# A change to a kernel

A Trainium2 kernel in Tile for eight cores. Each change is traced through the code before it is run; then its result is given, and at the end why.

## The inputs

From the reference program:

~~~python
D_MODEL = 1024
BATCH = 1
SEQ = 2048
DEPTH = 1
GRID_W = 64
HEAD_DIM = 64
ATTN_WIDTH = D_MODEL // 2
N_HEADS = ATTN_WIDTH // HEAD_DIM
N_KV_HEADS = max(1, N_HEADS // 4)
KV_WIDTH = N_KV_HEADS * HEAD_DIM
CONV_CH = D_MODEL - ATTN_WIDTH
CONV_GROUPS = 8
CONV_GROUP_DIM = CONV_CH // CONV_GROUPS
MIX_WIDTH = ATTN_WIDTH + CONV_CH
IN_COLS = ATTN_WIDTH + 2 * KV_WIDTH + 2 * CONV_CH
CONV_WIDTH = 31
FFN_CONV_WIDTH = 3
D_FF = (11 * D_MODEL // 4 + 127) // 128 * 128
ROPE_THETA = 10000.0
ROPE_FREQS = HEAD_DIM // 4
Q_BLOCK = 128
EPS = 1e-6
ALPHA = (2.0 * DEPTH) ** 0.25
BETA = (8.0 * DEPTH) ** -0.25
kernel_name = "hybrid_attn_conformer_convffn_deepnorm_adaln"
_first_inputs = setup_float32
_narrow_inputs = setup_float32
~~~

The reference program's inputs, by name, type and shape, before any split over the cores:

~~~text
x: bfloat16 [1, 2048, 1024]
c: bfloat16 [1, 1024]
w_ada: bfloat16 [1, 1024, 6144]
b_ada: bfloat16 [1, 6144]
w_in: bfloat16 [1, 1024, 1792]
q_norm_g: bfloat16 [1, 64]
k_norm_g: bfloat16 [1, 64]
conv_dw_w: bfloat16 [1, 31, 512]
conv_dw_b: bfloat16 [1, 512]
conv_ln_g: bfloat16 [1, 512]
conv_ln_b: bfloat16 [1, 512]
w_conv_pw2: bfloat16 [1, 512, 512]
attn_out_g: bfloat16 [1, 8, 64]
conv_out_g: bfloat16 [1, 8, 64]
w_o: bfloat16 [1, 1024, 1024]
ln1_g: bfloat16 [1, 1024]
ln1_b: bfloat16 [1, 1024]
w_up: bfloat16 [1, 1024, 5632]
ffn_dw_w: bfloat16 [1, 3, 5632]
ffn_dw_b: bfloat16 [1, 5632]
w_down: bfloat16 [1, 2816, 1024]
ln2_g: bfloat16 [1, 1024]
ln2_b: bfloat16 [1, 1024]
~~~

## The kernel

This version passes the check below. Parts that the changes do not touch are left out, as marked.

~~~python
from contextlib import ExitStack
import numpy as np
import concourse.bass as bass
import concourse.tile as tile
from concourse import libnrt, mybir
f32 = mybir.dt.float32
f32r = mybir.dt.float32r
bf = mybir.dt.bfloat16
AF = mybir.ActivationFunctionType
ALU = mybir.AluOpType
AX = mybir.AxisListType
PSUM = bass.MemoryType.PSUM
# ... lines 13 to 18 left out
def _tables():
    s = 2048
    inv = (10000.0 ** (-np.arange(16, dtype=np.float32) / np.float32(16))).astype(np.float32)
    t = np.arange(s)
    ar = (t // 64).astype(np.float32)[:, None] * inv
    ac = (t % 64).astype(np.float32)[:, None] * inv
    ang = np.concatenate([ar, ar, ac, ac], 1)
    ang = np.concatenate([ang, ang], 1).T
    cs = np.stack([np.cos(ang), np.sin(ang)], 1).astype(np.float32)
    rt = np.zeros((128, 128), np.float32)
    for b in range(0, 128, 32):
        for d in range(16):
            rt[b + 16 + d, b + d] = -1.0
            rt[b + d, b + 16 + d] = 1.0
    bo = np.zeros((128, 128), np.float32)
    bo[:64, :64] = 1 / 64
    bo[64:, 64:] = 1 / 64
    mk = np.ones((8, 128, 2), np.float32)
    mk[0, :, 0] = 0
    mk[7, :, 1] = 0
    id32 = np.tile(np.eye(32, dtype=np.float32), (4, 1))
    neg = np.zeros((128, 2), np.float32)
    neg[64, 0] = neg[0, 1] = -1.0
    consts = np.concatenate([np.eye(128, dtype=np.float32), rt, bo, id32, neg], 1)
    return np.ascontiguousarray(cs), np.ascontiguousarray(consts), mk
def weave(main, side, lo=0, hi=None):
    n = len(main) if hi is None else hi
    done = 0
    for i, step in enumerate(main):
        step()
        want = len(side) if i >= n - 1 else max(0, (i + 1 - lo)) * len(side) // max(1, n - lo)
        while done < want:
            side[done]()
            done += 1
    for k in range(done, len(side)):
        side[k]()
def kernel(tc, ins, outs):
    nc = tc.nc
    out = outs[0]
    PE, DVE, ACT, POOL, SP = nc.tensor, nc.vector, nc.scalar, nc.gpsimd, nc.sync
    pid = nc.partition_id()
    cs_np, const_np, mk_np = _tables()
    cs_d = nc.inline_tensor(cs_np)
    const_d = nc.inline_tensor(const_np)
    mk_d = nc.inline_tensor(mk_np)
    x = ins["x"][0]
    w_in = ins["w_in"][0].rearrange("(k p) n -> p k n", p=128)
    es = ExitStack()
    pool = lambda name, **kw: es.enter_context(tc.tile_pool(name=name, **kw))
    P = pool("pers", bufs=1)
    WU = pool("wup", bufs=3)
    W = pool("work", bufs=2)
    DR = es.enter_context(tc.tile_pool(name="dram", bufs=1, space=bass.MemoryType.DRAM))
    PS = ExitStack()
    ps = PS.enter_context(tc.tile_pool(name="ps1", bufs=1, space=PSUM))
    T = lambda shape, dt, name: P.tile(shape, dt, name=name)
    ring = {"b": ["s0", "s1", "s2"], "m": ["m0", "m1", "m2"], "x": ["x0"], "f": ["m0", "m1", "m2", "x0"], "pv": ["pv"]}
    def pt_(kind, name, shape, dt=f32):
        tag = ring[kind].pop(0)
        ring[kind].append(tag)
        return ps.tile(list(shape), dt, name=name, tag=tag, bufs=1)
    def pb(name, shape=(128, 512), dt=f32):
        return pt_("b", name, shape, dt)
    def px(name, shape=(128, 512), dt=f32):
        return pt_("x", name, shape, dt)
    MAN = ExitStack()
    MAN.enter_context(tc.manual_schedule(engines={mybir.EngineType.PE, mybir.EngineType.DVE, mybir.EngineType.Activation,
                                                  mybir.EngineType.Pool, mybir.EngineType.SP}))
    E1 = ExitStack()
    e1 = E1.enter_context(tc.tile_pool(name="e1", bufs=1, side="right"))
    E0 = ExitStack()
    e0 = E0.enter_context(tc.tile_pool(name="e0", bufs=1, side="right"))
    AT = ExitStack()
    at = AT.enter_context(tc.tile_pool(name="at", bufs=1))
    A_ = lambda shape, dt, name: at.tile(shape, dt, name=name)
    cc_t = T([128, 1], bf, "c_sb")
    SP.dma_start(out=cc_t[:], in_=ins["c"].rearrange("o p -> p o"))
    xo = T([128, 2, 1024], bf, "xo")
    wada = e0.tile([128, 2048], bf, name="wada")
    for t in range(2):
        SP.dma_start(out=xo[:, t, :], in_=x[bass.ds(pid * 256 + t * 128, 128), :])
    SP.dma_start(out=wada[:], in_=ins["w_ada"][0][:, 0:2048])
# ... lines 101 to 120 stand in the diff
    onet = T([128, 1], f32, "onet")
    DVE.memset(onet[:], 1.0)
    nhalf = T([128, 8], f32, "nhalf")
    POOL.memset(nhalf[:], -0.5)
    EG = T([128, 10, 16], bf, "EG")
    POOL.memset(EG[:], 0.0)
    ones512b = T([128, 128], bf, "ones512b")
    DVE.memset(ones512b[:], 1 / 512)
    vown = A_([128, 2, 2, 65], bf, "vown")
    DVE.memset(vown[:, :, :, 64:65], 1.0)
    mpad = A_([128, 2, 4, 65], f32r, "mpad")
    DVE.memset(mpad[:].bitcast(f32), 0.0)
    mB = A_([128, 2, 4], f32r, "mB")
    se = T([128, 1], f32, "se")
    DVE.tensor_scalar(se[:], cc_t[:], -43.0, None, op0=ALU.max)
    ACT.activation(se[:], se[:], AF.Exp, scale=-1.0)
    DVE.tensor_scalar(se[:], se[:], 1.0, None, op0=ALU.add)
    sr = T([128, 1], f32, "sr")
    DVE.reciprocal(sr[:], se[:])
    sc = T([128, 1], f32, "sc")
    DVE.tensor_tensor(sc[:], cc_t[:], sr[:], op=ALU.mult)
    shl = T([128, 2], bf, "shl")
    DVE.tensor_copy(shl[:, 0:1], sc[:])
    DVE.tensor_tensor(shl[:, 1:2], sc[:], shl[:, 0:1], op=ALU.subtract)
    KA = A_([128, 8, 256], f32r, "KA")
    KB = A_([128, 8, 256], f32r, "KB")
    qa = A_([128, 4, 256], f32r, "qa")
# ... lines 148 to 156 stand in the diff
        ve = W.tile([128, 1], f32, name="ve", bufs=3)
        rs = W.tile([128, 1], f32, name="rs", bufs=3)
        DVE.tensor_scalar(ve[0:rows, :], mv[0:rows, 1:2], EPS, None, op0=ALU.add)
        POOL.tensor_tensor(rs[0:rows, :], ve[0:rows, :], nhalf[0:rows, 0:1], op=ALU.pow)
        return mv, rs
    def stats_b(mv, rs, rows=128):
        nb = W.tile([128, 1], f32, name="nb", bufs=3)
        DVE.scalar_tensor_tensor(nb[0:rows, :], mv[0:rows, 0:1], -1.0, rs[0:rows, :], op0=ALU.mult, op1=ALU.mult)
        return nb
    def bn(st, src, h, rows=128):
        DVE.bn_stats(st[0:rows, h, :], src[:, h * 512:h * 512 + 512])
    new_st = lambda: W.tile([128, 2, 6], f32, name="st6", bufs=3)
    mod = T([128, 48], f32, "mod")
    mod1 = T([128, 16], f32, "mod1")
    vec = T([128, nrow1], f32, "vec")
    identb = T([128, 128], bf, "identb")
    def mod_mm(lo, hi, wsrc):
        n = hi - lo
        pm = (pb if lo == 0 else px)("pmod")
        for m in range(n):
            PE.matmul(pm[:, 2 * m:2 * m + 2], lhsT=wsrc[:, m * 128:m * 128 + 128], rhs=shl[:], start=True, stop=True)
        part = T([128, n], f32, f"part{lo}")
        DVE.tensor_reduce(part[:], pm[:, 0:2 * n].rearrange("p (m t) -> p m t", t=2), axis=AX.X, op=ALU.add)
        return part
    def mod_gather(lo, hi, part):
        allp = T([128, 8, hi - lo], f32, f"allp{lo}")
        with tc.collective(replica_groups=G8, shared_outs=[allp[:]], sems=1) as cc:
            cc.remote_dma_broadcast_einops(allp[:], part[:], remote_sem=cc.sems[0], repeat="R p f -> S p R f")
            cc.wait_inc(cc.sems[0], 16, acquire=[allp[:]])
        return allp
    def mod_sum(lo, hi, allp):
        DVE.tensor_reduce(mod[:, lo:hi], allp[:].rearrange("p r m -> p m r"), axis=AX.X, op=ALU.add)
        DVE.tensor_tensor(mod[:, lo:hi], mod[:, lo:hi], vec[:, lo:hi], op=ALU.add)
    xn = e0.tile([128, 2, 1024], f32r, name="xn")
    st0, st1 = new_st(), new_st()
    bn(st0, xo[:, 0, :], 0)
    bn(st0, xo[:, 0, :], 1)
    m0 = stats_a(st0)
    bn(st1, xo[:, 1, :], 0)
    nb0 = stats_b(*m0)
    ACT.activation(xn[:, 0, :], xo[:, 0, :], AF.Identity, bias=nb0[:], scale=m0[1][:])
    bn(st1, xo[:, 1, :], 1)
    m1_ = stats_a(st1)
# ... lines 200 to 246 stand in the diff
    u16 = e1.tile([128, 8, 288], bf, name="u16")
    pqk = pb("pq")
    for i, d in enumerate((0, 4, 1, 5, 2, 6, 3, 7)):
        pt = ptm[d // 2][:, d % 2, :]
        if d < 4:
            ACT.activation(u32[:, d, :], pt, AF.Identity, bias=mod[:, d:d + 1], scale=mod1[:, d:d + 1])
        else:
            DVE.tensor_scalar(u32[:, d, :], pt, mod1[:, d:d + 1], mod[:, d:d + 1], op0=ALU.mult, op1=ALU.add)
        PE.matmul(pqk[:, 0:256], lhsT=wqk[:, d, 512:640], rhs=u32[:, d, :], start=i == 0, stop=i == 7)
# ... lines 256 to 261 stand in the diff
        ACT.activation(sq[:, 0:n], pq[:, 0:n], AF.Square)
        og = off[gname]
        if n == 256:
            DVE.tensor_scalar(qg[:, 0:n], pq[:, 0:n], vec[:, og:og + 1], None, op0=ALU.mult)
# ... lines 266 to 276 stand in the diff
        if last:
            ACT.preload_act_table_set("exp_and_others")
        nt = n // 256
        v3 = lambda ap: ap[:, 0:n].rearrange("p (j t) -> p j t", t=256)
        cosb = cs[:, 0:1, :].to_broadcast([128, nt, 256])
        sinb = cs[:, 1:2, :].to_broadcast([128, nt, 256])
        t1 = qw.tile([128, 512], f32, name="t1", bufs=1)
        t2 = qw.tile([128, 512], f32, name="t2", bufs=1)
        (DVE if n == 256 else POOL).tensor_tensor(v3(t1), v3(qg[:].bitcast(f32)), cosb, op=ALU.mult)
# ... lines 286 to 329 stand in the diff
        DVE.tensor_copy(vown[:, :, :, 0:64], pvv[:])
# ... lines 331 to 339 stand in the diff
        if ch < 3:
            POOL.tensor_copy(wt[:, 0, :, 0:1], VA[:, 0, 0, 0, 0:1].unsqueeze(1).to_broadcast([128, 2, 1]))
        for vg in range(2):
            SP.dma_start(out=wt[:, :, vg, :], in_=wup[:, :, vg * 2816 + ch * 256:vg * 2816 + ch * 256 + 256])
        return wt
    wadb = wqb[:].rearrange("p k n -> p (k n)")
# ... lines 346 to 379 stand in the diff
        js = slice(jp * 2, jp * 2 + 2)
        m4 = W.tile([128, 2, 2, 4], f32, name="m4")
        def step(ji, ch):
            j = jp * 2 + ji
            mxs = [pt_("m", "mx", [128, 512]) for _ in range(2)]
            PE.matmul(mxs[0][:], lhsT=qa[0:64, j, qs],
                      rhs=KA[0:64, ch * 2:ch * 2 + 2, :].rearrange("p r t -> p (r t)"), start=True, stop=True)
            PE.matmul(mxs[1][:], lhsT=qb[64:128, j, qs],
                      rhs=KB[64:128, ch * 2:ch * 2 + 2, :].rearrange("p r t -> p (r t)"), start=True, stop=True)
            for kv in range(2):
                DVE.tensor_reduce(m4[:, ji, kv, ch:ch + 1], mxs[kv][:], axis=AX.X, op=ALU.max)
            if ji == 1 and ch == 3:
                DVE.tensor_reduce(mpad[:, qt, js, 64], m4[:, :, 0, :], axis=AX.X, op=ALU.max)
                DVE.tensor_reduce(mB[:, qt, js], m4[:, :, 1, :], axis=AX.X, op=ALU.max)
        def rows():
            pmx = px("pmx", (128, 4, 128))
            for ji in range(2):
                PE.matmul(pmx[0:65, ji, :], lhsT=mpad[:, qt, jp * 2 + ji, :], rhs=ident, start=True, stop=True)
            for ji in range(2):
                PE.matmul(pmx[0:1, 2 + ji, :], lhsT=mB[:, qt, jp * 2 + ji:jp * 2 + ji + 1], rhs=ident, start=True, stop=True)
# ... lines 400 to 438 stand in the diff
    e2 = E2.enter_context(tc.tile_pool(name="e2", bufs=1, side="right"))
    E3 = ExitStack()
    e3 = E3.enter_context(tc.tile_pool(name="e3", bufs=1, side="right"))
    wpw = e3.tile([128, 4, 512], bf, name="wpw")
    for c in range(2):
        for r in range(2):
            SP.dma_start(out=wpw[64 * c:64 * c + 64, 2 * r:2 * r + 2, :],
                         in_=ins["w_conv_pw2"][0].rearrange("(u c r i) n -> c r i u n", u=2, c=2, r=2)[c, r])
    wo = e2.tile([128, 8, 1024], bf, name="wo")
    wo_d = ins["w_o"][0]
    SP.dma_start(out=wo[:, 4:8, :], in_=wo_d[512:1024, :].rearrange("(k p) n -> p k n", p=128))
    for kv in range(2):
        SP.dma_start(out=wo[kv * 64:kv * 64 + 64, 0:4, :],
                     in_=wo_d[kv * 256:kv * 256 + 256, :].rearrange("(j d) n -> d j n", d=64))
    hc = e3.tile([128, 4, 256], bf, name="hc")
    pc = []
    def conv_begin():
        ring["m"] = ["m0", "m1", "m2"]
        ring["m"].pop()
        pc.append(px("pc0", (128, 2, 256)))
        pc.append(ps.tile([128, 2, 256], f32, name="pc1", tag="m2", bufs=1))
    def conv_end():
        for r in range(2):
            for u in range(2):
                q = 2 * r + u
                o_ = off["conv_dw_b"] + q
                if r:
                    DVE.tensor_scalar(hc[:, q, :], pc[r][:, u, :], vec[:, o_:o_ + 1], None, op0=ALU.add)
                else:
                    ACT.activation(hc[:, q, :], pc[r][:, u, :], AF.Identity, bias=vec[:, o_:o_ + 1])
        ring["m"] = ["m0", "m1", "m2"]
    def taps(u, lo, hi):
        for t in range(lo, hi):
            for c in range(2):
                for r in range(2):
                    PE.matmul(pc[r][64 * c:64 * c + 64, u, :], lhsT=dgw[64 * r:64 * r + 64, 2 * u + c, t, :],
                              rhs=hT[64 * r:64 * r + 64, 2 * u + c, 1 + t:257 + t], start=t == 0, stop=t == 30,
                              tile_position=(64 * r, 64 * c))
    cuts = [0, 4, 8, 12, 16, 20, 24, 28, 31]
    conv = [conv_begin] + [lambda u=u, i=i: taps(u, cuts[i], cuts[i + 1]) for u in range(2) for i in range(8)]
    def gates():
        mod_sum(16, 48, allp1)
        DVE.tensor_scalar(mod1[:, 8:16], mod[:, 32:40], 1.0, None, op0=ALU.add)
        gcol = T([128, 2, 8], f32r, "gcol")
        DVE.tensor_copy(gcol[:, 0, :], mod[:, 16:24])
        DVE.tensor_copy(gcol[:, 1, :], mod[:, 40:48])
        pgt = px("pgt", (16, 128))
        PE.transpose(pgt[:].bitcast(f32r), gcol[:].rearrange("p a b -> p (a b)"), ident)
        grow = T([16, 128], bf, "grow")
        ACT.copy(grow[:], pgt[:])
        gdram = DR.tile([16, 128], bf, name="gdram")
        SP.dma_start(out=gdram[:], in_=grow[:])
        SP.dma_start(out=gate[:].rearrange("p a b -> p (a b)"),
                     in_=gdram[:].rearrange("a b -> (a b)").partition_broadcast(128))
    gate = T([128, 2, 1024], bf, "gate")
    gb = e2.tile([128, 4, 1024], bf, name="gb")
    rows2 = e3.tile([88, 2, 128], bf, name="rows2")
    wd0 = e2.tile([128, 11, 1024], bf, name="wd0")
    wdd = ins["w_down"][0].rearrange("(k p) n -> p k n", p=128)
    def late_loads():
        for i, n in enumerate(("ln1_g", "ln1_b", "ln2_g", "ln2_b")):
            SP.dma_start(out=gb[:, i, :], in_=ins[n][0].partition_broadcast(128))
        SP.dma_start(out=rows2[0:44, 0, :], in_=ins["ffn_dw_b"][0].rearrange("(r p) -> r p", p=128))
        for i, (a, b) in enumerate([(44, 0), (0, 1), (44, 1)]):
            SP.dma_start(out=rows2[a:a + 44, b, :], in_=ins["ffn_dw_w"][0, i, :].rearrange("(r p) -> r p", p=128))
        SP.dma_start(out=wd0[:], in_=wdd[:, 0:11, :])
    def wo_scale(k, h):
        hs_ = slice(h * 512, h * 512 + 512)
        POOL.tensor_tensor(wo[:, k, hs_], wo[:, k, hs_], gate[:, 0, hs_], op=ALU.mult)
    cen = e3.tile([128, 4, 256], bf, name="cen")
    csq = e3.tile([128, 4, 256], bf, name="csq")
    hs = e3.tile([128, 4, 256], bf, name="hs")
    V = {}
    def c_mean():
        V["mu"] = px("pmu")
        for g in range(4):
            PE.matmul(V["mu"][:, 0:256], lhsT=ones512b[:], rhs=hc[:, g, :], start=g == 0, stop=g == 3)
    def c_cen(g):
        DVE.tensor_tensor(cen[:, g, :], hc[:, g, :], V["mu"][:, 0:256], op=ALU.subtract)
        ACT.activation(csq[:, g, :], cen[:, g, :], AF.Square)
    def c_var():
        pva = px("pva", (128, 2))
        for t in range(2):
            for g in range(4):
                PE.matmul(pva[:, t:t + 1], lhsT=csq[:, g, t * 128:t * 128 + 128], rhs=ones512b[:, 0:1], start=g == 0, stop=g == 3)
        va = e3.tile([128, 2], f32, name="va")
        DVE.tensor_scalar(va[:], pva[:], EPS, None, op0=ALU.add)
        V["vr"] = e3.tile([128, 2], f32, name="vr")
        POOL.tensor_tensor(V["vr"][:], va[:], nhalf[:, 0:2], op=ALU.pow)
    def c_bc():
        V["rs"] = prs = px("prs", (128, 256))
        for t in range(2):
            dg = e3.tile([128, 128], bf, name="dgt", bufs=2)
            DVE.tensor_scalar(dg[:], identb[:], V["vr"][:, t:t + 1], None, op0=ALU.mult)
            PE.matmul(prs[:, t * 128:t * 128 + 128], lhsT=onesb[:], rhs=dg[:], start=True, stop=True)
        V["rsb"] = e3.tile([128, 256], bf, name="rsb")
        ACT.copy(V["rsb"][:], prs[:])
    def c_norm(g):
        cn = e3.tile([128, 256], bf, name="cn", bufs=2)
        POOL.tensor_tensor(cn[:], cen[:, g, :], V["rsb"][:], op=ALU.mult)
        hn = e3.tile([128, 256], bf, name="hn", bufs=2)
        og, ob = off["conv_ln_g"] + g, off["conv_ln_b"] + g
        DVE.tensor_scalar(hn[:], cn[:], vec[:, og:og + 1], vec[:, ob:ob + 1], op0=ALU.mult, op1=ALU.add)
        sg = e3.tile([128, 256], f32, name="sgc", bufs=2)
        ACT.activation(sg[:], cn[:], AF.Tanh, scale=vech[:, g:g + 1], bias=vech[:, 4 + g:5 + g])
        V[g] = (hn, sg)
    def c_silu(g):
        hn, sg = V[g]
        DVE.scalar_tensor_tensor(hs[:, g, :], sg[:], 1.0, hn[:], op0=ALU.add, op1=ALU.mult)
    conv_ln = [c_mean] + [lambda g=g: c_cen(g) for g in range(4)] + [c_var, lambda: None, c_bc, lambda: c_norm(0), lambda: c_norm(1),
               lambda: (c_silu(0), c_norm(2)), lambda: (c_silu(1), c_norm(3)), lambda: (c_silu(2), c_silu(3))]
    def pw_a(t):
        V["pw"] = pw = px("ppw")
        for k in range(4):
            PE.matmul(pw[:], lhsT=hs[:, k, t * 128:t * 128 + 128], rhs=wpw[:, k, :], start=k == 0, stop=k == 3)
        V["yw"] = yw = e3.tile([128, 512], f32, name="yw")
        V["sq"] = sq = e3.tile([128, 512], f32, name="sqw")
        ACT.activation(sq[:], pw[:], AF.Square)
        DVE.tensor_copy(yw[:], pw[:])
    def pw_b(t):
        ss = e3.tile([128, 8], f32, name="wss")
        DVE.tensor_reduce(ss[:], V["sq"][:].rearrange("p (g d) -> p g d", d=64), axis=AX.X, op=ALU.add)
        DVE.tensor_scalar(ss[:], ss[:], 1 / 64, 4 * EPS, op0=ALU.mult, op1=ALU.add)
        V["wr"] = wr = e3.tile([128, 8], f32, name="wrr")
        POOL.tensor_tensor(wr[:], ss[:], nhalf[:], op=ALU.pow)
    def pw_c(t):
        V["yn"] = yn = e3.tile([128, 512], bf, name="yn")
        DVE.tensor_tensor(yn[:].rearrange("p (g d) -> p g d", d=64), V["yw"][:].rearrange("p (g d) -> p g d", d=64),
                          V["wr"][:].unsqueeze(2).to_broadcast([128, 8, 64]), op=ALU.mult)
    def pw_d(t):
        ptt = px("pty", (128, 4, 128), bf)
        for g in range(4):
            PE.transpose(ptt[:, g, :], V["yn"][:, g * 128:g * 128 + 128], identb[:])
        for g in range(4):
            og = off["conv_out_g"] + g
            ACT.activation(mixT[:, 4 + g, t * 128:t * 128 + 128], ptt[:, g, :], AF.Copy, scale=vec[:, og:og + 1])
# ... lines 575 to 578 left out
    def attend(qt, jp):
        qs = slice(qt * 128, qt * 128 + 128)
        js = slice(jp * 2, jp * 2 + 2)
        po = pt_("pv", "po", [128, 2, 2, 65], f32)
        pts = {}
        D = {}
        def step(kt):
            if kt < 16:
                pst = pb("pst")
                for kv, (KK, qq) in enumerate(((KA, qa), (KB, qb))):
                    PE.matmul(pst[:, kv * 256:kv * 256 + 256], lhsT=KK[:, kt // 2, (kt % 2) * 128:(kt % 2) * 128 + 128],
                              rhs=qq[:, js, qs], start=True, stop=True)
                pt = W.tile([128, 2, 2, 128], bf, name="pT", tag="pT", bufs=6)
                ACT.activation(pt[:].rearrange("p a b c -> p (a b c)"), pst[:], AF.Exp, scale=0.125)
                pts[kt] = pt
            if kt >= LAG:
                k2 = kt - LAG
                pt = pts.pop(k2)
                for kv in range(2):
                    for ji in range(2):
                        PE.matmul(po[:, kv, ji, :], lhsT=pt[:, kv, ji, :], rhs=VA[:, k2 // 2, k2 % 2, kv, :],
                                  start=(k2 == 0 and kv == 0 and ji == 0), stop=(k2 == 15 and kv == 1 and ji == 1),
                                  skip_group_check=True)
        def fa():
            D["osb"] = osb = W.tile([128, 2, 2, 65], f32, name="osb")
            ACT.copy(osb[:], po[:])
            D["sq"] = sq = W.tile([128, 2, 2, 65], f32, name="osq")
            ACT.activation(sq[:], osb[:], AF.Square)
        def fb():
            sq = D["sq"]
            ss = W.tile([128, 2, 2], f32, name="oss")
            DVE.tensor_reduce(ss[:], sq[:, :, :, 0:64], axis=AX.X, op=ALU.add)
            l2 = W.tile([128, 2, 2], f32, name="ol2")
            DVE.tensor_scalar(l2[:], sq[:, :, :, 64], EPS, None, op0=ALU.mult)
            DVE.scalar_tensor_tensor(ss[:], ss[:], 1 / 64, l2[:], op0=ALU.mult, op1=ALU.add)
            D["rr"] = rr = W.tile([128, 2, 2], f32, name="orr")
            POOL.tensor_tensor(rr[:].rearrange("p a b -> p (a b)"), ss[:].rearrange("p a b -> p (a b)"), nhalf[:, 0:4],
                               op=ALU.pow)
        def fc():
            ot = W.tile([128, 2, 2, 64], bf, name="ot")
            DVE.tensor_tensor(ot[:].rearrange("p j v d -> p v j d"), D["osb"][:, :, :, 0:64],
                              D["rr"][:].unsqueeze(3).to_broadcast([128, 2, 2, 64]), op=ALU.mult)
            ptt = px("ptt", (128, 2, 128), bf)
            for ji in range(2):
                PE.transpose(ptt[:, ji, :], ot[:, ji, :, :].rearrange("p v d -> p (v d)"), identb[:])
            for ji in range(2):
                og = off["attn_out_g"] + jp * 2 + ji
                ACT.activation(mixT[:, jp * 2 + ji, qs], ptt[:, ji, :], AF.Copy, scale=vec[:, og:og + 1])
        return [lambda kt=kt: step(kt) for kt in range(16 + LAG)], [fa, fb, lambda: None, fc]
    x1 = T([128, 2, 1024], bf, "x1")
    u2 = T([128, 8, 258], bf, "u2")
    def res_ln(psum, resid, gi, dst):
# ... lines 631 to 633 left out
        st = new_st()
        H = lambda h: slice(h * 512, h * 512 + 512)
        def half(h):
            DVE.scalar_tensor_tensor(y[:, H(h)], resid[:, H(h)], ALPHA, psum[h][:], op0=ALU.mult, op1=ALU.add)
            DVE.bn_stats(st[:, h, :], y[:, H(h)])
        def stats():
            R["m"] = stats_a(st)
        def norm():
            mv, rs = R["m"]
            nb = stats_b(mv, rs)
            ACT.activation(xb[:, H(0)], y[:, H(0)], AF.Identity, bias=nb[:], scale=rs[:])
            DVE.tensor_scalar(xb[:, H(1)], y[:, H(1)], mv[:, 0:1], rs[:], op0=ALU.subtract, op1=ALU.mult)
        def aff(h):
            DVE.tensor_tensor(xb[:, H(h)], xb[:, H(h)], gb[:, gi, H(h)], op=ALU.mult)
            DVE.tensor_tensor(dst[h][:], xb[:, H(h)], gb[:, gi + 1, H(h)], op=ALU.add)
        return half, stats, norm, aff
    def post(qt):
        qs = slice(qt * 128, qt * 128 + 128)
        pw = [pt_("m", "pwo", [128, 512]) for _ in range(2)]
        half, stats, norm, aff = res_ln(pw, xo[:, qt, :], 0, [x1[:, qt, 0:512], x1[:, qt, 512:1024]])
        R = {}
        def mm(n, ks):
            for k in ks:
                PE.matmul(pw[n][:], lhsT=mixT[:, k, qs], rhs=wo[:, k, n * 512:n * 512 + 512], start=k == 4, stop=k == 3)
        def aff_bn(h):
            aff(h)
            if h == 1:
                R["st"] = new_st()
            bn(R["st"], x1[:, qt, :], h)
        def st2():
            R["m"] = stats_a(R["st"])
        def norm2():
# ... lines 666 to 668 left out
            ACT.activation(x2[:, 0:512], x1[:, qt, 0:512], AF.Identity, bias=nb[:], scale=rs[:])
            DVE.tensor_scalar(x2[:, 512:1024], x1[:, qt, 512:1024], mv[:, 0:1], rs[:], op0=ALU.subtract, op1=ALU.mult)
            R["pt"] = pt_("m", "pu2", [128, 8, 128], bf)
        def tr(ds):
            for d in ds:
                PE.transpose(R["pt"][:, d, :], R["x2"][:, d * 128:d * 128 + 128], identb[:])
            for d in ds:
                dst = u2[:, d, 1 + qt * 128:129 + qt * 128]
                if d % 2:
                    DVE.tensor_scalar(dst, R["pt"][:, d, :], mod1[:, 8 + d:9 + d], mod[:, 24 + d:25 + d], op0=ALU.mult, op1=ALU.add)
                else:
                    ACT.activation(dst, R["pt"][:, d, :], AF.Identity, bias=mod[:, 24 + d:25 + d], scale=mod1[:, 8 + d:9 + d])
# ... lines 681 to 706 left out
    PM.close()
    MAN = ExitStack()
    MAN.enter_context(tc.manual_schedule(engines={mybir.EngineType.PE, mybir.EngineType.DVE, mybir.EngineType.Activation,
                                                  mybir.EngineType.Pool, mybir.EngineType.SP}))
    fv = T([128, 2, 88], f32, "fv")
    pfv = px("pf", (128, 2, 128), bf)
    for i in range(2):
        PE.transpose(pfv[:, i, 0:88], rows2[:, i, :], identb[0:88, 0:88])
# ... lines 715 to 718 left out
    PS.close()
    ed = T([128, 2, 8], bf, "ed")
# ... lines 721 to 726 left out
    DVE.tensor_copy(u2[:, :, 0], EG[:, bass.ds(pid, 1), 8:16].rearrange("p o f -> p (o f)"))
    DVE.tensor_copy(u2[:, :, 257], EG[:, bass.ds(pid + 2, 1), 0:8].rearrange("p o f -> p (o f)"))
    AT.close()
    E3.close()
    F = ExitStack()
    cpool = F.enter_context(tc.tile_pool(name="cp", bufs=1, side="right"))
    fs = F.enter_context(tc.tile_pool(name="fs", bufs=1))
    pf = F.enter_context(tc.tile_pool(name="ps2", bufs=1, space=PSUM))
    wd1 = fs.tile([128, 11, 1024], bf, name="wd1")
    SP.dma_start(out=wd1[:], in_=wdd[:, 11:22, :])
    Cs = [cpool.tile([128, 7, 1024], bf, name=f"C{qt}") for qt in range(2)]
    wds = lambda k: (wd0, wd1)[k // 11][:, k % 11, :]
    for k in range(22):
        POOL.tensor_tensor(wds(k), wds(k), gate[:, 1, :], op=ALU.mult)
    MAN.close()
    act = fs.tile([128, 22, 256], bf, name="act")
    for ch in range(11):
        wt = wts[ch] if ch < 3 else load_wu(ch)
        for s in range(2):
            c = ch * 2 + s
            res = []
            for vg in (1, 0):
                pu = pf.tile([128, 512], f32, name="pu", tag="pu", bufs=4)
                for k in range(8):
                    PE.matmul(pu[:, 0:258], lhsT=wt[:, k, vg, s * 128:s * 128 + 128], rhs=u2[:, k, :], start=k == 0, stop=k == 7)
# ... lines 752 to 754 left out
                ACT.activation(t[:], pu[:, 0:256], AF.Identity, bias=w(-1), scale=w(0))
                t2 = fs.tile([128, 256], f32, name="tc2", tag="tc2", bufs=4)
                DVE.scalar_tensor_tensor(t2[:], pu[:, 1:257], w(1), t[:], op0=ALU.mult, op1=ALU.add)
                t3 = fs.tile([128, 256], bf, name="tc3", tag="tc3", bufs=4)
                DVE.scalar_tensor_tensor(t3[:], pu[:, 2:258], w(2), t2[:], op0=ALU.mult, op1=ALU.add)
# ... lines 760 to 762 left out
            DVE.tensor_tensor(act[:, c, :], ge[:], res[1][:], op=ALU.mult)
            if c >= 8:
                z = c - 8
                DVE.tensor_scalar(Cs[z // 7][:, z % 7, :], act[:, c, 0:1].to_broadcast([128, 1024]), 0.0, None, op0=ALU.mult)
# ... lines 767 to 769 left out
    for qt in range(2):
        pd = []
        for n in range(2):
            pdn = pf.tile([128, 512], f32, name="pd", tag="pd", bufs=4)
            pd.append(pdn)
            for k in range(22):
                PE.matmul(pdn[:], lhsT=act[:, k, qt * 128:qt * 128 + 128], rhs=wds(k)[:, n * 512:n * 512 + 512],
# ... lines 777 to 786 left out
        for h in (1, 0):
            SP.dma_start(out=out4[qt][:, 0, h * 512:h * 512 + 512], in_=zo[h][:])
        for arm in tc.SwitchCoreId([mybir.EngineType.Pool], n=512):
# ... lines 790 to 796 left out
            for h in (1, 0):
                sem = cc.sems[2 * qt + h]
                if r:
                    mask = libnrt.get_dma_mask_from_physical(arm.pa.phys, dst.phys)
                    cc.remote_dma(C[:, r - 1, h * 512:h * 512 + 512], zo[h][:], remote_sem=sem, pid=dst.pnc,
# ... lines 802 to 805 left out
        for h in (1, 0):
            SP.dma_start(out=out4[qt][:, 1:8, h * 512:h * 512 + 512], in_=C[:, :, h * 512:h * 512 + 512])
    CCS.close()
    F.close()
    E2.close()
    es.close()
~~~

## The check

Each version is built for the chip and then run in the instruction-level simulator with its race detector on. The run must end, and the outputs must be finite and agree with the reference within bounds. A version can fail by a data race, a semaphore race, a deadlock, NaN or inf, wrong values, a read of memory that it has not written, or a refusal by the build. The simulator fills memory that was never written with NaN and refuses most reads of bytes that still belong to an earlier tile. Tile gives a tile its slot at its first write; tiles of one tag take their slots in the order in which the code first writes them, while other ready work may be reordered; a deadlock over slots is found when the kernel is built. The race detector takes semaphore waits and drains, with what follows from them, as order. Queue order serves between TensorE's matmuls and transposes, except in the row-tile case below; on another engine it does not order a compute instruction's write after an earlier compute instruction's read, whatever the distance. It also counts as data races, when nothing orders them, two engines on one PSUM bank and 32-partition quadrant, reads included; two matmuls from different row tiles of one tiling mode into one bank and quadrant; and two Pool instructions in which different Q7 cores both read or both write the same 16 partitions, the cores being counted from each operand's start partition. A wait on an engine's compute instruction covers its earlier compute instructions. Most reads of SBUF or PSUM bytes last written under another tensor's name are refused, padding included.

## Change 1, to the kernel above

~~~diff
--- before.py
+++ after.py
@@ -101,20 +101,40 @@
     cf = T([128, 418], f32r, "cf")
     POOL.dma_start(out=cf[:], in_=const_d[:, :])
     ident, rotT, bones, id32 = cf[:, 0:128], cf[:, 128:256], cf[:, 256:384], cf[:, 384:416]
+    rows1 = e1.tile([128, 128], bf, name="rows1")
+    off = {"b_ada": 0, "q_norm_g": 48, "k_norm_g": 49}
+    SP.dma_start(out=rows1[0:48, :], in_=ins["b_ada"][0].rearrange("(r p) -> r p", p=128))
+    xh = e1.tile([32, 1024], bf, name="xh")
+    SP.dma_start(out=xh[0:16, :], in_=x[bass.ds(((pid + 7) % 8) * 256 + 240, 16), :])
+    SP.dma_start(out=xh[16:32, :], in_=x[bass.ds(((pid + 1) % 8) * 256, 16), :])
     wkv = e1.tile([128, 8, 256], bf, name="wkv")
     SP.dma_start(out=wkv[:], in_=w_in[:, :, 512:768])
     wqb = e1.tile([128, 8, 512], bf, name="wqb")
     SP.dma_start(out=wqb[:, 0:4, :], in_=w_in[:, 0:4, 0:512])
-    rows1 = e1.tile([128, 128], bf, name="rows1")
-    off = {"b_ada": 0, "q_norm_g": 48, "k_norm_g": 49}
-    SP.dma_start(out=rows1[0:48, :], in_=ins["b_ada"][0].rearrange("(r p) -> r p", p=128))
     for n in ("q_norm_g", "k_norm_g"):
         for kv in range(2):
-            SP.dma_start(out=rows1[off[n]:off[n] + 1, kv * 64:kv * 64 + 64], in_=ins[n][0:1, :])
-    xh = e1.tile([32, 1024], bf, name="xh")
-    SP.dma_start(out=xh[0:16, :], in_=x[bass.ds(((pid + 7) % 8) * 256 + 240, 16), :])
-    SP.dma_start(out=xh[16:32, :], in_=x[bass.ds(((pid + 1) % 8) * 256, 16), :])
+            ACT.dma_start(out=rows1[off[n]:off[n] + 1, kv * 64:kv * 64 + 64], in_=ins[n][0:1, :])
+    cdw = e1.tile([31, 512], bf, name="cdw")
+    ACT.dma_start(out=cdw[:], in_=ins["conv_dw_w"][0])
+    o = 64
+    for n in ("conv_dw_b", "conv_ln_g", "conv_ln_b"):
+        off[n] = o
+        for r in range(2):
+            (ACT if n == "conv_dw_b" else SP).dma_start(
+                out=rows1[o + 2 * r:o + 2 * r + 2, :].rearrange("u (c i) -> u c i", i=64),
+                in_=ins[n][0].rearrange("(u c r i) -> r u c i", u=2, c=2, r=2)[r])
+        o += 4
+    off["attn_out_g"] = o
+    for kv in range(2):
+        SP.dma_start(out=rows1[o:o + 4, kv * 64:kv * 64 + 64], in_=ins["attn_out_g"][0, kv * 4:kv * 4 + 4, :])
+    o += 4
+    off["conv_out_g"] = o
+    SP.dma_start(out=rows1[o:o + 4, :], in_=ins["conv_out_g"][0].rearrange("(r k) d -> r (k d)", k=2))
     nrow1 = 84
+    mk = T([128, 2], f32, "mk")
+    SP.dma_start(out=mk[:], in_=mk_d[bass.ds(pid, 1), :, :].rearrange("o p f -> (o p) f"))
+    cs = A_([128, 2, 256], f32, "cs")
+    SP.dma_start(out=cs[:], in_=cs_d[:, :, bass.ds(pid * 256, 256)])
     ACT.preload_act_table_set("natural_log_exp_and_others")
     epst = T([128, 1], f32, "epst")
     DVE.memset(epst[:], EPS)
@@ -148,9 +168,6 @@
     qb = A_([128, 4, 256], f32r, "qb")
     POOL.memset(qa[64:128].bitcast(f32), 0.0)
     POOL.memset(qb[0:64].bitcast(f32), 0.0)
-    zb = lambda lo, c: cf[lo:lo + 64, c:c + 1].bitcast(f32).unsqueeze(2).to_broadcast([64, 8, 256])
-    ACT.copy(KA[64:128, :, :], zb(64, 416))
-    ACT.copy(KB[0:64, :, :], zb(0, 417))
     def stats_a(st, rows=128):
         mv = W.tile([128, 2], f32, name="mv", bufs=3)
         DVE.bn_aggr(mv[0:rows, :], st[0:rows, :, :].rearrange("p a b -> p (a b)"))
@@ -200,47 +217,41 @@
     part0 = mod_mm(0, 16, wada)
     nb1 = stats_b(*m1_)
     ACT.activation(xn[:, 1, :], xo[:, 1, :], AF.Identity, bias=nb1[:], scale=m1_[1][:])
+    DVE.tensor_copy(identb[:], ident.bitcast(f32))
+    sth = new_st()
+    bn(sth, xh[:], 0, 32)
+    bn(sth, xh[:], 1, 32)
+    mh, rh = stats_a(sth, 32)
     allp0 = mod_gather(0, 16, part0)
-    DVE.tensor_copy(identb[:], ident.bitcast(f32))
+    zb = lambda lo, c: cf[lo:lo + 64, c:c + 1].bitcast(f32).unsqueeze(2).to_broadcast([64, 8, 256])
+    ACT.copy(KA[64:128, :, :], zb(64, 416))
+    ACT.copy(KB[0:64, :, :], zb(0, 417))
+    ptm = [pt_("f", "ptr", [128, 2, 256]) for _ in range(4)]
+    def x_tr(t):
+        for d in range(8):
+            PE.transpose(ptm[d // 2][:, d % 2, t * 128:128 + t * 128].bitcast(f32r), xn[:, t, d * 128:d * 128 + 128], ident)
+    x_tr(0)
     pv = pb("pvec", (128, 128), bf)
     PE.transpose(pv[:, 0:50], rows1[0:50, :], identb[0:50, 0:50])
-    DVE.tensor_copy(vec[:, 0:50], pv[:, 0:50])
-    ptm = [pt_("f", "ptr", [128, 2, 256]) for _ in range(4)]
-    for t in range(2):
-        for d in range(8):
-            PE.transpose(ptm[d // 2][:, d % 2, t * 128:128 + t * 128].bitcast(f32r), xn[:, t, d * 128:d * 128 + 128], ident)
+    x_tr(1)
+    pv2 = pt_("pv", "pvec2", [128, 5, 128], bf)
+    pv4 = pb("pvec3", (128, 128), bf)
+    PE.transpose(pv4[:, 0:nrow1 - 64], rows1[64:nrow1, :], identb[64:nrow1, 64:nrow1])
+    for g in range(4):
+        PE.transpose(pv2[:, g, 0:31], cdw[:, g * 128:g * 128 + 128], identb[0:31, 0:31])
     wqk = e1.tile([128, 8, 640], f32r, name="wqk")
-    DVE.tensor_copy(wqk[:, :, 512:640], wkv[:, :, 0:128])
     def cast(eng, kh, kv):
-        ks = slice(kh * 4, kh * 4 + 4)
         for k in range(kh * 4, kh * 4 + 4, 2):
             eng.tensor_copy(wqk[:, k:k + 2, 0:512].rearrange("p k (j c) -> p k j c", c=128)[:, :, :, kv * 64:kv * 64 + 64],
                             wqb[:, k:k + 2, kv * 256:kv * 256 + 256].rearrange("p k (j d) -> p k j d", d=64))
-    cast(DVE, 0, 0)
-    cast(DVE, 0, 1)
+    DVE.tensor_copy(vec[:, 0:50], pv[:, 0:50])
+    DVE.tensor_copy(wqk[:, :, 512:640], wkv[:, :, 0:128])
+    cast(POOL, 0, 0)
+    cast(POOL, 0, 1)
     mod_sum(0, 16, allp0)
     DVE.tensor_scalar(mod1[:, 0:8], mod[:, 8:16], 1.0, None, op0=ALU.add)
     DVE.tensor_copy(wqb[:, 4, 0:1], mod[:, 0:1])
     SP.dma_start(out=wqb[:, 4:8, :], in_=w_in[:, 4:8, 0:512])
-    cs = A_([128, 2, 256], f32, "cs")
-    SP.dma_start(out=cs[:], in_=cs_d[:, :, bass.ds(pid * 256, 256)])
-    mk = T([128, 2], f32, "mk")
-    SP.dma_start(out=mk[:], in_=mk_d[bass.ds(pid, 1), :, :].rearrange("o p f -> (o p) f"))
-    o = 64
-    for n in ("conv_dw_b", "conv_ln_g", "conv_ln_b"):
-        off[n] = o
-        for r in range(2):
-            SP.dma_start(out=rows1[o + 2 * r:o + 2 * r + 2, :].rearrange("u (c i) -> u c i", i=64),
-                         in_=ins[n][0].rearrange("(u c r i) -> r u c i", u=2, c=2, r=2)[r])
-        o += 4
-    off["attn_out_g"] = o
-    for kv in range(2):
-        SP.dma_start(out=rows1[o:o + 4, kv * 64:kv * 64 + 64], in_=ins["attn_out_g"][0, kv * 4:kv * 4 + 4, :])
-    o += 4
-    off["conv_out_g"] = o
-    SP.dma_start(out=rows1[o:o + 4, :], in_=ins["conv_out_g"][0].rearrange("(r k) d -> r (k d)", k=2))
-    cdw = e1.tile([31, 512], bf, name="cdw")
-    SP.dma_start(out=cdw[:], in_=ins["conv_dw_w"][0])
     wglu = e1.tile([128, 8, 1024], bf, name="wglu")
     SP.dma_start(out=wglu[:, :, 512:1024], in_=w_in[:, :, 1280:1792])
     u32 = e1.tile([128, 8, 256], f32r, name="u32")
@@ -256,6 +267,9 @@
     E0.close()
     QW = ExitStack()
     qw = QW.enter_context(tc.tile_pool(name="qw", bufs=1, side="right"))
+    xhn = e1.tile([32, 1024], bf, name="xhn")
+    kown = A_([128, 256], f32r, "kown")
+    VA = A_([128, 8, 2, 2, 65], bf, "VA")
     def qk_a(pq, n, gname):
         sq = qw.tile([128, 512], f32r, name="sq", bufs=2)
         qg = qw.tile([128, 512], f32r, name="qg", bufs=2)
@@ -266,11 +280,13 @@
         else:
             ACT.activation(qg[:, 0:n], pq[:, 0:n], AF.Copy, scale=vec[:, og:og + 1])
         return sq, qg
-    def qk_b(sq, qg, n, last=False):
+    def qk_p(sq, qg, n):
         pms = pb("pms")
         PE.matmul(pms[:, 0:n], lhsT=bones, rhs=sq[:, 0:n], start=True, stop=True)
         pr = pb("prot")
         PE.matmul(pr[:, 0:n], lhsT=rotT, rhs=qg[:, 0:n], start=True, stop=True)
+        return qg, pms, pr
+    def qk_b(qg, pms, pr, n, last=False):
         lg = qw.tile([128, 512], f32, name="lg", bufs=1)
         ACT.activation(lg[:, 0:n], pms[:, 0:n], AF.Ln, bias=epst[:])
         ACT.activation(lg[:, 0:n], lg[:, 0:n], AF.Exp, scale=-0.5)
@@ -286,44 +302,75 @@
         DVE.tensor_tensor(v3(t2), v3(pr), sinb, op=ALU.mult)
         DVE.tensor_tensor(t2[:, 0:n], t2[:, 0:n], t1[:, 0:n], op=ALU.add)
         return t2, lg
-    xhn = e1.tile([32, 1024], bf, name="xhn")
-    kown = A_([128, 256], f32r, "kown")
+    def q_mm(pq, jj, ks, js=(0, 1)):
+        for k in ks:
+            for j in js:
+                PE.matmul(pq[:, j * 256:j * 256 + 256], lhsT=wqk[:, k, (jj * 2 + j) * 128:(jj * 2 + j) * 128 + 128],
+                          rhs=u32[:, k, :], start=k == 0 and j == js[0], stop=k == 7, skip_group_check=True)
+    def q_fin(jj, t2, lg):
+        for q, lo in ((qa, 0), (qb, 64)):
+            h = slice(lo, lo + 64)
+            DVE.tensor_tensor(q[h, jj * 2:jj * 2 + 2, :].rearrange("p j t -> p (j t)"), t2[h, :], lg[h, :], op=ALU.mult)
+    hT = A_([128, 4, 288], bf, "hT")
+    ring["g"] = ["x0", "pv", "s0", "s1", "s2"]
+    sgs, pgs, pas = {}, {}, {}
+    def glu_g(g):
+        pgs[g] = pt_("g", "pgg", [128, 512])
+        for k in range(8):
+            c0 = 512 + g * 128
+            PE.matmul(pgs[g][:, 0:288], lhsT=wglu[:, k, c0:c0 + 128], rhs=u16[:, k, :], start=k == 0, stop=k == 7)
+    def glu_t(g):
+        sgs[g] = qw.tile([128, 288], f32, name="sg", bufs=2)
+        ACT.activation(sgs[g][:], pgs[g][:, 0:288], AF.Tanh, scale=0.5)
+    def glu_a(g):
+        pas[g] = pt_("g", "pga", [128, 512])
+        for k in range(8):
+            PE.matmul(pas[g][:, 0:288], lhsT=wglu[:, k, g * 128:g * 128 + 128], rhs=u16[:, k, :], start=k == 0, stop=k == 7)
+    def glu_h(g):
+        DVE.scalar_tensor_tensor(hT[:, g, :], sgs[g][:], 1.0, pas[g][:, 0:288], op0=ALU.add, op1=ALU.mult)
+    DVE.tensor_copy(vec[:, 64:nrow1], pv4[:, 0:nrow1 - 64])
+    for c in range(2):
+        DVE.tensor_copy(u16[:, 4 * c:4 * c + 4, 16:272], u32[:, 4 * c:4 * c + 4, :].bitcast(f32))
+    sq, qg = qk_a(pqk, 256, "k_norm_g")
     cast(POOL, 1, 0)
-    sq, qg = qk_a(pqk, 256, "k_norm_g")
-    t2, lg = qk_b(sq, qg, 256)
+    cast(POOL, 1, 1)
+    pq0 = pt_("f", "pq0", [128, 512])
+    ks_ = qk_p(sq, qg, 256)
+    DVE.tensor_scalar(xhn[:], xh[:], mh[0:32, 0:1], rh[0:32, :], op0=ALU.subtract, op1=ALU.mult)
+    q_mm(pq0, 0, range(4))
+    t2, lg = qk_b(*ks_, 256)
     DVE.tensor_tensor(kown[:], t2[:, 0:256], lg[:, 0:256], op=ALU.mult)
     DVE.tensor_copy(wglu[:, 0, 0:1], kown[:, 0:1])
     SP.dma_start(out=wglu[:, :, 0:256], in_=w_in[:, :, 768:1024])
     SP.dma_start(out=wglu[:, :, 256:512], in_=w_in[:, :, 1024:1280])
-    cast(DVE, 1, 1)
-    VA = A_([128, 8, 2, 2, 65], bf, "VA")
-    def q_proj(jj):
-        pq = pb("pq")
-        for j in range(2):
-            for k in range(8):
-                PE.matmul(pq[:, j * 256:j * 256 + 256], lhsT=wqk[:, k, (jj * 2 + j) * 128:(jj * 2 + j) * 128 + 128],
-                          rhs=u32[:, k, :], start=k == 0, stop=k == 7)
-        return qk_a(pq, 512, "q_norm_g")
-    def q_fin(jj, s):
-        t2, lg = qk_b(*s, 512, jj == 1)
-        for q, lo in ((qa, 0), (qb, 64)):
-            h = slice(lo, lo + 64)
-            DVE.tensor_tensor(q[h, jj * 2:jj * 2 + 2, :].rearrange("p j t -> p (j t)"), t2[h, :], lg[h, :], op=ALU.mult)
+    ph = pb("phalo", (128, 8, 32), bf)
+    for d in range(8):
+        PE.transpose(ph[:, d, :], xhn[:, d * 128:d * 128 + 128], identb[0:32, 0:32])
+    ht = qw.tile([128, 8, 32], bf, name="ht", tag="ht", bufs=1)
+    b3 = lambda ap: ap.unsqueeze(2).to_broadcast([128, 8, 32])
+    DVE.tensor_tensor(ht[:], ph[:], b3(mod1[:, 0:8]), op=ALU.mult)
+    DVE.tensor_tensor(ht[:], ht[:], b3(mod[:, 0:8]), op=ALU.add)
+    DVE.tensor_scalar(u16[:, :, 0:16], ht[:, :, 0:16], mk[:, 0:1], None, op0=ALU.mult)
+    DVE.tensor_scalar(u16[:, :, 272:288], ht[:, :, 16:32], mk[:, 1:2], None, op0=ALU.mult)
+    id64b = T([128, 64], bf, "id64b")
+    DVE.tensor_tensor(id64b[:], identb[:, 0:64], identb[:, 64:128], op=ALU.add)
+    cw = A_([128, 4, 31], bf, "cw")
+    DVE.tensor_scalar(cw[:], pv2[:, 0:4, 0:31], 0.5, None, op0=ALU.mult)
+    vech = T([128, 8], f32, "vech")
+    DVE.tensor_scalar(vech[:], vec[:, off["conv_ln_g"]:off["conv_ln_g"] + 8], 0.5, None, op0=ALU.mult)
+    onesb = T([128, 128], bf, "onesb")
+    DVE.memset(onesb[:], 1.0)
+    dgw = A_([128, 4, 31, 64], bf, "dgw")
+    def dg(g, lo, hi):
+        POOL.tensor_tensor(dgw[:, g, lo:hi], id64b[:].unsqueeze(1).to_broadcast([128, hi - lo, 64]),
+                           cw[:, g, lo:hi].unsqueeze(2).to_broadcast([128, hi - lo, 64]), op=ALU.mult)
     with tc.collective(replica_groups=G8, shared_outs=[KA[0:64, :, :], KB[64:128, :, :], VA[:]], sems=2) as cc:
         cc.remote_dma_broadcast_einops(KA[0:64, :, :], kown[0:64, :], remote_sem=cc.sems[0], repeat="R p f -> S p R f")
         cc.remote_dma_broadcast_einops(KB[64:128, :, :], kown[64:128, :], remote_sem=cc.sems[0],
                                        repeat="R p f -> S p R f")
-        s0 = q_proj(0)
-        for c in range(4):
-            DVE.tensor_copy(u16[:, 2 * c:2 * c + 2, 16:272], u32[:, 2 * c:2 * c + 2, :].bitcast(f32))
-        sth = new_st()
-        bn(sth, xh[:], 0, 32)
-        bn(sth, xh[:], 1, 32)
-        mh, rh = stats_a(sth, 32)
-        s1 = q_proj(1)
-        q_fin(0, s0)
-        DVE.tensor_scalar(xhn[:], xh[:], mh[0:32, 0:1], rh[0:32, :], op0=ALU.subtract, op1=ALU.mult)
-        pvv = pt_("pv", "pvv", [128, 2, 2, 64], f32)
+        q_mm(pq0, 0, range(4, 8))
+        sq0, qg0 = qk_a(pq0, 512, "q_norm_g")
+        pvv = pt_("b", "pvv", [128, 2, 2, 64])
         for t in range(2):
             for k in range(8):
                 PE.matmul(pvv[:, t], lhsT=u16[:, k, 16 + t * 128:144 + t * 128], rhs=wkv[:, k, 128:256], start=k == 0, stop=k == 7)
@@ -331,9 +378,23 @@
         cc.remote_dma_broadcast_einops(VA[:].rearrange("p r a b c -> p r (a b c)"),
                                        vown[:].rearrange("p a b c -> p (a b c)"),
                                        remote_sem=cc.sems[1], repeat="R p f -> S p R f")
-        q_fin(1, s1)
+        pq1 = pt_("f", "pq1", [128, 512])
+        q_mm(pq1, 1, range(8), (0,))
+        p0 = qk_p(sq0, qg0, 512)
+        q_mm(pq1, 1, range(8), (1,))
+        t2, lg = qk_b(*p0, 512)
+        q_fin(0, t2, lg)
+        glu_g(0)
+        sq1, qg1 = qk_a(pq1, 512, "q_norm_g")
+        p1 = qk_p(sq1, qg1, 512)
+        t2, lg = qk_b(*p1, 512, True)
+        glu_t(0)
+        glu_g(1)
+        glu_t(1)
+        dg(0, 0, 16)
         cc.wait_inc(cc.sems[0], 32, acquire=[KA[0:64, :, :], KB[64:128, :, :]])
         cc.wait_inc(cc.sems[1], 16, acquire=[VA[:]])
+    fin1 = lambda: q_fin(1, t2, lg)
     wup = ins["w_up"][0].rearrange("(k p) n -> p k n", p=128)
     def load_wu(ch):
         wt = WU.tile([128, 8, 2, 256], bf, name="wu", tag="wu", bufs=3)
@@ -346,34 +407,9 @@
     POOL.tensor_copy(wadb[:, 0:1], VA[:, 0, 0, 0, 0:1])
     SP.dma_start(out=wadb, in_=ins["w_ada"][0][:, 2048:6144])
     wts = [load_wu(ch) for ch in range(3)]
-    MAN.close()
-    ph = pt_("pv", "phalo", [128, 8, 32], bf)
-    for d in range(8):
-        PE.transpose(ph[:, d, :], xhn[:, d * 128:d * 128 + 128], identb[0:32, 0:32])
-    ht = qw.tile([128, 8, 32], bf, name="ht", tag="ht", bufs=1)
-    b3 = lambda ap: ap.unsqueeze(2).to_broadcast([128, 8, 32])
-    DVE.tensor_tensor(ht[:], ph[:], b3(mod1[:, 0:8]), op=ALU.mult)
-    DVE.tensor_tensor(ht[:], ht[:], b3(mod[:, 0:8]), op=ALU.add)
-    DVE.tensor_scalar(u16[:, :, 0:16], ht[:, :, 0:16], mk[:, 0:1], None, op0=ALU.mult)
-    DVE.tensor_scalar(u16[:, :, 272:288], ht[:, :, 16:32], mk[:, 1:2], None, op0=ALU.mult)
-    pv = pt_("pv", "pvec2", [128, 5, 128], bf)
-    pv4 = px("pvec3", (128, 128), bf)
-    PE.transpose(pv4[:, 0:nrow1 - 64], rows1[64:nrow1, :], identb[64:nrow1, 64:nrow1])
-    for g in range(4):
-        PE.transpose(pv[:, g, 0:31], cdw[:, g * 128:g * 128 + 128], identb[0:31, 0:31])
-    DVE.tensor_copy(vec[:, 64:nrow1], pv4[:, 0:nrow1 - 64])
-    cw = A_([128, 4, 31], bf, "cw")
-    DVE.tensor_scalar(cw[:], pv[:, 0:4, 0:31], 0.5, None, op0=ALU.mult)
-    vech = T([128, 8], f32, "vech")
-    DVE.tensor_scalar(vech[:], vec[:, off["conv_ln_g"]:off["conv_ln_g"] + 8], 0.5, None, op0=ALU.mult)
-    id64b = T([128, 64], bf, "id64b")
-    DVE.tensor_tensor(id64b[:], identb[:, 0:64], identb[:, 64:128], op=ALU.add)
-    onesb = T([128, 128], bf, "onesb")
-    POOL.memset(onesb[:], 1.0)
-    dgw = A_([128, 4, 31, 64], bf, "dgw")
-    for g in range(4):
-        POOL.tensor_tensor(dgw[:, g], id64b[:].unsqueeze(1).to_broadcast([128, 31, 64]),
-                           cw[:, g, :].unsqueeze(2).to_broadcast([128, 31, 64]), op=ALU.mult)
+    dg(0, 16, 31)
+    for g in range(1, 4):
+        dg(g, 0, 31)
     mixT = T([128, 8, 256], bf, "mixT")
     def smax(qt, jp):
         qs = slice(qt * 128, qt * 128 + 128)
@@ -400,39 +436,36 @@
             ACT.copy(qa[64:65, js, qs], pmx[64:65, 0:2, :])
             ACT.copy(qb[0:1, js, qs], pmx[0:1, 2:4, :])
         return [lambda a=a, b=b: step(a, b) for a in range(2) for b in range(4)], rows
-    hT = A_([128, 4, 288], bf, "hT")
-    glu = []
-    sgs = {}
-    def glu_g(g):
-        pg_ = pb("pgg")
-        for k in range(8):
-            c0 = 512 + g * 128
-            PE.matmul(pg_[:, 0:288], lhsT=wglu[:, k, c0:c0 + 128], rhs=u16[:, k, :], start=k == 0, stop=k == 7)
-        sg = qw.tile([128, 288], f32, name="sg", bufs=2)
-        ACT.activation(sg[:], pg_[:, 0:288], AF.Tanh, scale=0.5)
-        sgs[g] = sg
-    pas = {}
-    def glu_a(g):
-        pas[g] = pb("pga")
-        for k in range(8):
-            PE.matmul(pas[g][:, 0:288], lhsT=wglu[:, k, g * 128:g * 128 + 128], rhs=u16[:, k, :], start=k == 0, stop=k == 7)
-    def glu_h(g):
-        DVE.scalar_tensor_tensor(hT[:, g, :], sgs[g][:], 1.0, pas[g][:, 0:288], op0=ALU.add, op1=ALU.mult)
-    glu = [lambda: glu_g(0), lambda: glu_a(0), lambda: glu_g(1), lambda: (glu_h(0), glu_a(1)), lambda: glu_g(2),
-           lambda: (glu_h(1), glu_a(2)), lambda: glu_g(3), lambda: (glu_h(2), glu_a(3))]
     S0, R0 = smax(0, 0)
     S1, R1 = smax(0, 1)
     S2, R2 = smax(1, 0)
     S3, R3 = smax(1, 1)
-    glu[0]()
     S0[0]()
-    for i in range(1, 8):
-        S0[i]()
-        glu[i]()
+    glu_a(0)
+    S0[1]()
+    fin1()
+    glu_h(0)
+    glu_g(2)
+    S0[2]()
+    glu_t(2)
+    glu_a(1)
+    S0[3]()
+    glu_h(1)
+    glu_g(3)
+    S0[4]()
+    glu_t(3)
+    glu_a(2)
+    S0[5]()
+    glu_h(2)
+    glu_a(3)
+    S0[6]()
+    S0[7]()
+    ring["b"] = ["s0", "s1", "s2"]
     part1 = mod_mm(16, 48, wadb)
     allp1 = mod_gather(16, 48, part1)
     R0()
     glu_h(3)
+    MAN.close()
     QW.close()
     E1.close()
     E2 = ExitStack()
~~~

### Trace

1. The diff, hunk by hunk.
- Loads: `rows1`, `xh`, `cdw`, `mk` and `cs` move up; some go to `ACT.dma_start`.
- The `KA`/`KB` fills from `zb` move after the first gather. The `xh` statistics move before it.
- `ptm` is filled by `x_tr(0)`, `x_tr(1)`; `pvec2` (tag pv) and `pvec3` (ring b) are transposed early; `cast(…,0,…)` goes to Pool.
- `qk_b` is split into `qk_p` and `qk_b`. `q_mm` replaces `q_proj`, with `pq0`, `pq1` on ring f. A new ring "g" aliases x0, pv, s0, s1, s2.
- Halo, `cw`, `vech`, `onesb` and `dgw` come before or within the K/V collective.
- The GLU is interleaved by hand with `S0`; `fin1` is deferred; `MAN.close()` moves behind `glu_h(3)`.

2. Are all rows of `rows1` and `vec` written before use? The offsets run 64, 68, 72 for the conv vectors, 76 for `attn_out_g`, 80 for `conv_out_g`, and end at 84 = `nrow1`. Rows 0–49 come from `b_ada` and the two norm vectors. The transposes read `rows1[0:50]` and `rows1[64:84]`; rows 50–63 are not read. `identb[64:84,64:84]` starts at partition 64 like its data. `identb` is now copied before every transpose that uses it. The ACT queue issues HWDGE copies without cast, which the Trainium skill's DMA page allows, and Tile makes PE wait for them. Every byte has a writer.

3. Do the statistics tiles overflow their three buffers? `st0`, `st1`, `sth` are three; `mv` and `rs` likewise. `mh`, `rh` are read by `xhn` before the next `new_st()` in the printed order. Pool's power for `xh` precedes the gather, so it does not sit behind that wait. The scheme fits.

4. Ring b, bank by bank: pmod s0, pvec s1, pvec3 s2, pqk s0, pms s1, prot s2, phalo s0, pvv s1, pms s2, prot s0, pms s1, prot s2. The order is manual, so each previous reader must be issued earlier. `vec[:, 0:50]` frees s1 and `vec[:, 64:nrow1]` frees s2 before the K `qk_p`. `qk_a` frees pqk before phalo. The K `Ln` frees s1 before pvv; the K `t2` multiply frees s2 before the next pms. The two `ht` steps read phalo before the q0 prot takes s0. `vown` frees s1 and `qk_b(*p0, 512)` frees s2 before `p1`. Twelve calls leave the ring at s0, s1, s2. No tile waits for a later reader.

5. Ring g: `glu_g(0)` x0, `glu_g(1)` pv, `glu_a(0)` s0, `glu_g(2)` s1, `glu_a(1)` s2, `glu_g(3)` x0, `glu_a(2)` pv, `glu_a(3)` s0. Does aliasing ring b close a cycle? x0 was `ptm[3]`, read for d = 6, 7. pv was `pvec2`, read by `cw`. s0 was the q0 prot, s1 the q1 pms, s2 the q1 prot; their readers are in `qk_b`, issued earlier. In the second lap x0 needs `glu_t(0)`, pv needs `glu_t(1)`, and s0 needs `glu_h(0)`, all printed before. `pmod` then takes x0 after `glu_t(3)`, `pmx` after the part reduction. Each edge points backwards.

6. `sg` has two buffers. `glu_t(2)` needs `glu_h(0)`, issued before it; that needs `glu_a(0)`, which on PE follows only `S0[0]`. `glu_t(3)` needs `glu_h(1)`, also earlier. `lg`, `t1`, `t2` have one buffer each: `q_fin(0, …)` is issued before the second 512-column `qk_b`, and no further one precedes `fin1`. `sq` and `qg` reuse the K buffers at q1, whose PE and DVE reads are past.

7. Accumulation in `pq0`: the only start is k = 0, j = 0. It clears the bank's bits, as the Trainium skill's PSUM page states. At k = 0, j = 1 the bits over columns 256–511 are clear, so the matmul overwrites. k = 1 to 3 add. The phalo transposes lie in another bank. k = 4 to 7 resume with no start and stop at 7 in both halves. In `pq1` the second call has `js=(1,)`, so it starts again at j = 1. Does that spoil j = 0? That half has finished its eight terms; only bits are cleared, and nothing adds to it again. The bytes stay.

8. `pq0` takes m0 and `pq1` m1 from ring f. `ptm[0]` and `ptm[1]` have been read by the `u32` loop. `S0[0]` takes m0 and m1 after the `qk_a` reads. Then `S0[1]` takes m2 and m0, the second after the DVE reduction.

9. `fin1` binds `t2`, `lg` late. Between definition and call the printed lines rebind neither in `kernel`; `qk_b` has its own locals. It writes j = 2, 3 of `qa` and `qb`, while `S0` reads j = 0, 1. `S1` reads the rest later. No overlap and no stale operand.

10. Pool's queue: casts 0, casts 1, K sends, V send, `t1` for q0, `t1` for q1, `dg(0, 0, 16)`, waits. The second casts need `wqb[:, 4:8]`, loaded after `mod_sum`; the K sends need `kown`; V needs `vown`, which DVE produces ahead of the q0 rotation. Does any of these depend on a Pool instruction behind it? K's path uses DVE for n == 256, so no. The waits follow all sends on every core. The new Pool operands start at partition 0 in SBUF, so cores match partitions. `dgw` is covered for tap ranges 0–16, 16–31 and groups 1–3.

11. `u16`: columns 16–271 from `u32`, 0–15 and 272–287 from `ht`, all before `glu_g(0)`. `mk` is loaded. `xhn` covers 32 rows, and `phalo` 8×32 columns. The `wglu` gating copy precedes its DMA. The `zb` fills of `KA[64:128]`, `KB[0:64]` are disjoint from the received halves and precede S0's `R0` use and `attend`. Tile order covers them.

12. The table: `preload_act_table_set("exp_and_others")` follows q1's Ln and Exp, and the first Tanh comes after it; that set holds tanh. The same tiles stay in the same pools, so space does not grow. `QW` and `E1` close after `glu_h(3)` and after `mod_mm(16, 48, wadb)`.

13. Weighing: no place led to a failure. The riskiest new access is ring g taking s0–s2 from ring b under manual order; it is closed because the readers in `qk_b(*p0, 512)` and `qk_b(sq1…)`'s successor `qk_b(*p1, 512, True)` are issued first (the printed name is `qk_p(sq1, qg1, 512)` for the matmuls). Lines 681 to 706 are not printed and carry no weight. The forecast is that the version passes.

Verdict before the run: it passes the check (chance of passing: 82 in 100).

### Result

The version passed the check.

## Why change 1 passed

A near version deadlocked:

~~~text
concourse.bass_interp.DeadlockException: Deadlock detected!
Tile prot_348 (needed by I-349, InstMatmult from kernel.py::287) is waiting for a slot of tag 's2' of pool 'ps1' (bufs=1); all of that tag's slots are held by pvec3_288.
If the tiles on a line above must be live at the same time, raise bufs= for their tag or give some of them another tag.
Core 0, ins I-351, InstMatmult from kernel.py::308 deadlocked waiting for instruction I-349, InstMatmult from kernel.py::287 to start in instruction I-351
Core 0, ins I-352, InstMatmult from kernel.py::308 deadlocked waiting for instruction I-351, InstMatmult from kernel.py::308 to start in instruction I-352
[cut]
~~~

From that version to this one:

~~~diff
--- before.py
+++ after.py
@@ -329,4 +329,5 @@
     def glu_h(g):
         DVE.scalar_tensor_tensor(hT[:, g, :], sgs[g][:], 1.0, pas[g][:, 0:288], op0=ALU.add, op1=ALU.mult)
+    DVE.tensor_copy(vec[:, 64:nrow1], pv4[:, 0:nrow1 - 64])
     for c in range(2):
         DVE.tensor_copy(u16[:, 4 * c:4 * c + 4, 16:272], u32[:, 4 * c:4 * c + 4, :].bitcast(f32))
@@ -356,5 +357,4 @@
     cw = A_([128, 4, 31], bf, "cw")
     DVE.tensor_scalar(cw[:], pv2[:, 0:4, 0:31], 0.5, None, op0=ALU.mult)
-    DVE.tensor_copy(vec[:, 64:nrow1], pv4[:, 0:nrow1 - 64])
     vech = T([128, 8], f32, "vech")
     DVE.tensor_scalar(vech[:], vec[:, off["conv_ln_g"]:off["conv_ln_g"] + 8], 0.5, None, op0=ALU.mult)
~~~

The place most easily broken is bank s2. Ring b hands its slots out as pmod s0, pvec s1, pvec3 s2, pqk s0, pms s1, prot s2, so the K rotation's `prot` needs the slot that `pvec3` holds. Under the manual schedule each engine keeps the printed order. The only reader of `pv4` is `DVE.tensor_copy(vec[:, 64:nrow1], pv4[:, 0:nrow1 - 64])`; here it stands before the `u16` copies, `qk_a` and `qk_p`, and waits only for the early `pvec3` transpose and for earlier DVE work, none of which needs `prot`.

The near version put that copy after `cw`. On the DVE queue it then stood behind the `t2` multiply, which reads `pr`, and behind the `ht` steps. So `prot` waited for the copy to release s2, while the copy waited its turn behind an instruction that needs `prot`. The message names this slot: `prot_348` waits for tag 's2', held by `pvec3_288`; the `q_mm` matmuls behind it on PE are listed as waiting. The DVE half of the cycle is in the cut part, so it is likely, read from the code. The rule comes from the message and the code: a slot passes on only after the old tile's last reader, and that reader must not be queued behind the new tile's users.

On a chip. No chip run of this version is shown, and a pass in the simulator leaves that open.

The trace in hindsight. The forecast was right. Step 4 decided it: it gave `pvec3` s2, gave `prot` s2, and named "`vec[:, 64:nrow1]` frees s2 before the K `qk_p`". The near run confirms that this line is needed, and the pass settles the ring g doubt of step 5.

Step 10 is false in "The waits follow all sends on every core", taken as Pool's queue order: `cc.wait_inc` by default executes nothing and holds no engine; later accesses to `KA`, `KB` and `VA` wait for the counts. No cycle arises either way. Step 3 makes the same mistake in "so it does not sit behind that wait", if that wait is the gather's `cc.wait_inc`, which is not on Pool's queue.

Three details are also wrong, without effect on the forecast. Step 1 puts `dgw` before or within the K/V collective, but only `dg(0, 0, 16)` is there; `dg(0, 16, 31)` and groups 1 to 3 come after it. In step 4 only the first of the two `ht` steps reads phalo; the second reads `ht`. In step 11 `R0` does not use the `zb` fills: it reads neither `KA` nor `KB`.

Step 13 left out lines 681 to 706 and said so. It ranked ring g as the riskiest access; the near failure was within ring b, `pvec3` to `prot`.

To carry over. When a change to a manually ordered kernel moves a PSUM tile's allocation ahead of others on a one-buffer ring, find the next tile to take that slot and check that the old tile's last reader is issued before any instruction, on the same engine, that depends on the new tile.
